# A change to a kernel

A Trainium2 kernel in Tile. Each change is traced through the code before it is run; then its result is given, and at the end why.

## The reference

~~~python
import math
import jax, jax.numpy as jnp
from jax import lax
import numpy as np
D_MODEL = 2048
BATCH = 1
SEQ = 256
DEPTH = 1
CHUNK = 64
N_MIXERS = 2
EPS = 1e-6
GLA_HEADS = 4
GLA_KEY_WIDTH = D_MODEL // 2
GLA_VAL_WIDTH = D_MODEL
GLA_DK = GLA_KEY_WIDTH // GLA_HEADS
GLA_DV = GLA_VAL_WIDTH // GLA_HEADS
GLA_GATE_RANK = 16
GLA_GATE_TEMP = 16.0
GLA_IN_WIDTH = 2 * GLA_KEY_WIDTH + 2 * GLA_VAL_WIDTH + GLA_GATE_RANK
S5_WIDTH = D_MODEL // 2
S5_GROUP = 16
S5_GROUPS = S5_WIDTH // S5_GROUP
S5_STATE = 64
S5_DT_MIN = 1e-3
S5_DT_MAX = 1e-1
S5_EIG_CLIP = -1e-4
MLP_HIDDEN = 4 * D_MODEL
kernel_name = "hybrid_gla_s5_stream_block"
def _rmsnorm(x, g):
    xf = x.astype(jnp.float32)
    y = xf * lax.rsqrt(jnp.mean(xf * xf, axis=-1, keepdims=True) + EPS)
    return (y * g.astype(jnp.float32)).astype(x.dtype)
def _gla_mixer(h, w_in, w_gate_up, b_gate, o_norm, w_out):
    bsz, seq, _ = h.shape
    nc = seq // CHUNK
    proj = h @ w_in
    q, k, v, r, g_low = jnp.split(
        proj,
        [GLA_KEY_WIDTH, 2 * GLA_KEY_WIDTH, 2 * GLA_KEY_WIDTH + GLA_VAL_WIDTH,
         2 * GLA_KEY_WIDTH + 2 * GLA_VAL_WIDTH], axis=-1)
    log_a = jax.nn.log_sigmoid((g_low @ w_gate_up + b_gate).astype(jnp.float32)) / GLA_GATE_TEMP
    def to_chunks(t, dh):
        return t.reshape(bsz, nc, CHUNK, GLA_HEADS, dh).transpose(1, 0, 3, 2, 4).astype(jnp.float32)
    qc = to_chunks(q, GLA_DK) * (GLA_DK ** -0.5)
    kc = to_chunks(k, GLA_DK)
    vc = to_chunks(v, GLA_DV)
    ac = to_chunks(log_a, GLA_DK)
    cum = jnp.cumsum(ac, axis=3)
    total = cum[:, :, :, -1:, :]
    k_dec = kc * jnp.exp(total - cum)
    chunk_decay = jnp.exp(total[:, :, :, 0, :])
    def step(state, xs):
        q_c, k_c, v_c, d_c = xs
        state = d_c[..., None] * state + jnp.einsum('bhck,bhcv->bhkv', k_c, v_c)
        return state, jnp.einsum('bhck,bhkv->bhcv', q_c, state)
    s0 = jnp.zeros((bsz, GLA_HEADS, GLA_DK, GLA_DV), jnp.float32)
    _, o = lax.scan(step, s0, (qc, k_dec, vc, chunk_decay))
    o = o * lax.rsqrt(jnp.mean(o * o, axis=-1, keepdims=True) + EPS) * o_norm.astype(jnp.float32)
    o = o.transpose(1, 0, 3, 2, 4).reshape(bsz, seq, GLA_VAL_WIDTH).astype(h.dtype)
    return (o * jax.nn.silu(r)) @ w_out
def _s5_mixer(h, w_in, lam_re, lam_im, log_dt, b_re, b_im, c_re, c_im, d_skip, w_out):
    bsz, seq, _ = h.shape
    u = (h @ w_in).astype(jnp.float32)
    ug = u.reshape(bsz, seq, S5_GROUPS, S5_GROUP)
    lr = jnp.minimum(lam_re.astype(jnp.float32), S5_EIG_CLIP)
    li = lam_im.astype(jnp.float32)
    dt = jnp.exp(log_dt.astype(jnp.float32))[:, None]
    mag = jnp.exp(lr * dt)
    ang = li * dt
    ab_re = mag * jnp.cos(ang)
    ab_im = mag * jnp.sin(ang)
    den = lr * lr + li * li
    nr = ab_re - 1.0
    f_re = (nr * lr + ab_im * li) / den
    f_im = (ab_im * lr - nr * li) / den
    br = b_re.astype(jnp.float32)
    bi = b_im.astype(jnp.float32)
    bb_re = f_re[..., None] * br - f_im[..., None] * bi
    bb_im = f_re[..., None] * bi + f_im[..., None] * br
    bu_re = jnp.einsum('gnc,blgc->blgn', bb_re, ug)
    bu_im = jnp.einsum('gnc,blgc->blgn', bb_im, ug)
    a_re = jnp.broadcast_to(ab_re, bu_re.shape)
    a_im = jnp.broadcast_to(ab_im, bu_im.shape)
    def combine(e1, e2):
        a1r, a1i, b1r, b1i = e1
        a2r, a2i, b2r, b2i = e2
        return (a2r * a1r - a2i * a1i,
                a2r * a1i + a2i * a1r,
                a2r * b1r - a2i * b1i + b2r,
                a2r * b1i + a2i * b1r + b2i)
    _, _, x_re, x_im = lax.associative_scan(combine, (a_re, a_im, bu_re, bu_im), axis=1)
    y = (jnp.einsum('gcn,blgn->blgc', c_re.astype(jnp.float32), x_re)
         - jnp.einsum('gcn,blgn->blgc', c_im.astype(jnp.float32), x_im))
    y = y.reshape(bsz, seq, S5_WIDTH) + d_skip.astype(jnp.float32) * u
    y = jax.nn.gelu(y).astype(h.dtype)
    val, gate = jnp.split(y @ w_out, 2, axis=-1)
    return val * jax.nn.sigmoid(gate)
def _sq_relu_mlp(h, w_up, w_down):
    a = jax.nn.relu(h @ w_up)
    return (a * a) @ w_down
def setup_inputs(seed: int = 0) -> dict:
    key = jax.random.key(seed)
    ks = jax.random.split(key, 24)
    n_gla = len(range(0, DEPTH, N_MIXERS))
    n_s5 = len(range(1, DEPTH, N_MIXERS))
    res_scale = (2 * DEPTH) ** -0.5
    def nrm(k, shape, scale):
        return jax.random.normal(k, shape, jnp.float32) * scale
    def gain(k, shape):
        return 1.0 + 0.02 * jax.random.normal(k, shape, jnp.float32)
    lam_im0 = math.pi * jnp.arange(S5_STATE, dtype=jnp.float32)
    return {
        'x': jax.random.normal(ks[0], (BATCH, SEQ, D_MODEL), jnp.float32),
        'gla_norm': gain(ks[1], (n_gla, D_MODEL)),
        'gla_w_in': nrm(ks[2], (n_gla, D_MODEL, GLA_IN_WIDTH), D_MODEL ** -0.5),
        'gla_w_gate_up': nrm(ks[3], (n_gla, GLA_GATE_RANK, GLA_KEY_WIDTH), GLA_GATE_RANK ** -0.5),
        'gla_b_gate': 1.0 + 0.1 * jax.random.normal(ks[4], (n_gla, GLA_KEY_WIDTH), jnp.float32),
        'gla_o_norm': gain(ks[5], (n_gla, GLA_DV)),
        'gla_w_out': nrm(ks[6], (n_gla, GLA_VAL_WIDTH, D_MODEL), GLA_VAL_WIDTH ** -0.5 * res_scale),
        's5_norm': gain(ks[7], (n_s5, D_MODEL)),
        's5_w_in': nrm(ks[8], (n_s5, D_MODEL, S5_WIDTH), D_MODEL ** -0.5),
        's5_lam_re': -0.5 + 0.01 * jax.random.normal(ks[9], (n_s5, S5_GROUPS, S5_STATE), jnp.float32),
        's5_lam_im': lam_im0 + 0.01 * jax.random.normal(ks[10], (n_s5, S5_GROUPS, S5_STATE), jnp.float32),
        's5_log_dt': jax.random.uniform(ks[11], (n_s5, S5_GROUPS), jnp.float32,
                                        minval=math.log(S5_DT_MIN), maxval=math.log(S5_DT_MAX)),
        's5_b_re': nrm(ks[12], (n_s5, S5_GROUPS, S5_STATE, S5_GROUP), (2 * S5_GROUP) ** -0.5),
        's5_b_im': nrm(ks[13], (n_s5, S5_GROUPS, S5_STATE, S5_GROUP), (2 * S5_GROUP) ** -0.5),
        's5_c_re': nrm(ks[14], (n_s5, S5_GROUPS, S5_GROUP, S5_STATE), (2 * S5_STATE) ** -0.5),
        's5_c_im': nrm(ks[15], (n_s5, S5_GROUPS, S5_GROUP, S5_STATE), (2 * S5_STATE) ** -0.5),
        's5_d': jax.random.normal(ks[16], (n_s5, S5_WIDTH), jnp.float32),
        's5_w_out': nrm(ks[17], (n_s5, S5_WIDTH, 2 * D_MODEL), S5_WIDTH ** -0.5 * res_scale),
        'mlp_norm': gain(ks[18], (DEPTH, D_MODEL)),
        'mlp_w_up': nrm(ks[19], (DEPTH, D_MODEL, MLP_HIDDEN), D_MODEL ** -0.5),
        'mlp_w_down': nrm(ks[20], (DEPTH, MLP_HIDDEN, D_MODEL), MLP_HIDDEN ** -0.5 * res_scale),
        'final_norm': gain(ks[21], (D_MODEL,)),
    }
def reference(x, gla_norm, gla_w_in, gla_w_gate_up, gla_b_gate, gla_o_norm, gla_w_out,
              s5_norm, s5_w_in, s5_lam_re, s5_lam_im, s5_log_dt, s5_b_re, s5_b_im,
              s5_c_re, s5_c_im, s5_d, s5_w_out, mlp_norm, mlp_w_up, mlp_w_down, final_norm):
    h = x
    for i in range(DEPTH):
        j = i // N_MIXERS
        if i % N_MIXERS == 0:
            h = h + _gla_mixer(_rmsnorm(h, gla_norm[j]), gla_w_in[j], gla_w_gate_up[j],
                               gla_b_gate[j], gla_o_norm[j], gla_w_out[j])
        else:
            h = h + _s5_mixer(_rmsnorm(h, s5_norm[j]), s5_w_in[j], s5_lam_re[j], s5_lam_im[j],
                              s5_log_dt[j], s5_b_re[j], s5_b_im[j], s5_c_re[j], s5_c_im[j],
                              s5_d[j], s5_w_out[j])
        h = h + _sq_relu_mlp(_rmsnorm(h, mlp_norm[i]), mlp_w_up[i], mlp_w_down[i])
    return _rmsnorm(h, final_norm)
_drawn_inputs = setup_inputs
def setup_inputs(seed=0):
    import zlib
    import numpy as np
    out = dict(_drawn_inputs(seed))
    spreads = {}
    factors = {'gla_norm': 3.213,
     'gla_b_gate': 2.736,
     'gla_o_norm': 6.637,
     'mlp_norm': 12.239,
     'final_norm': 7.629}
    for name, (base, spread) in spreads.items():
        noise = np.random.default_rng([zlib.crc32(name.encode()), seed]).standard_normal(out[name].shape)
        drawn = base * np.exp(spread * noise) if base else spread * noise
        out[name] = __import__('jax').numpy.asarray(drawn.astype(out[name].dtype))
    for name, factor in factors.items():
        out[name] = (out[name] * factor).astype(out[name].dtype)
    return out
~~~

## The kernel

This version passes the check below. Parts that the changes do not touch are left out, as marked.

~~~python
from collections import deque
from contextlib import ExitStack
import concourse.bass as bass
import concourse.tile as tile
from concourse import mybir
from concourse._compat import with_exitstack
from concourse.masks import make_identity
F32 = mybir.dt.float32
F32R = mybir.dt.float32r
AF = mybir.ActivationFunctionType
ALU = mybir.AluOpType
P = 128
T = 256
NT = T // P
D = 2048
KT = D // P
HEADS = 4
DK = 256
DV = 512
KEYW = HEADS * DK
RANK = 16
CHUNK = 64
GATE_TEMP = 16.0
HID = 8192
EPS = 1e-6
G = 1024
GT = 512
WMAX = G + RANK
SLOT = 1088
WRAP = 16
ROW = 320
OFF = 48
EVEN = 5
ROUNDS = HID // G
LEAD = 9
UP, RAWS, SUMS = 24, 24, 18
CYCLE = 2 * UP + RAWS + SUMS
WARM = 9
FINE = 3
SAME_V = (12, 14)
SAME_R = (2, 5), (5, 7)
SAME_O = (4, 6), (5, 7)
@with_exitstack
def tile_gla_mlp(ctx, tc, x, xt, cols, w_vg, w_in, w_gate, w_out, w_up, w_down, final_norm, out):
    nc = tc.nc
    const = ctx.enter_context(tc.tile_pool(name="const", bufs=1))
    tmp = ctx.enter_context(tc.tile_pool(name="tmp", bufs=2))
    st = ctx.enter_context(tc.tile_pool(name="st", bufs=4))
    turnp = ctx.enter_context(tc.tile_pool(name="turnp", bufs=1))
    mixer = ExitStack()
    later = mixer.enter_context(tc.tile_pool(name="later", bufs=2))
    mid = mixer.enter_context(tc.tile_pool(name="mid", bufs=1))
    vals = mixer.enter_context(tc.tile_pool(name="vals", bufs=2))
    wpool = mixer.enter_context(tc.tile_pool(name="wpool", bufs=5))
    acc_p = ctx.enter_context(tc.tile_pool(name="acc_p", bufs=6, space=bass.MemoryType.PSUM))
    aux_p = ctx.enter_context(tc.tile_pool(name="aux_p", bufs=2, space=bass.MemoryType.PSUM))
    def acc_banks(n):
        return [acc_p.tile([P, 512], F32, tag="acc", name="acc") for _ in range(n)]
    def aux_bank():
        return aux_p.tile([P, 512], F32, tag="aux", name="aux")
    side = deque()
    def pump(n=1):
        with tc.issue_after(last_hi[0].ins), tc.issue_after(last_lo[0].ins):
            for _ in range(n):
                if side:
                    side.popleft()()
    def flush():
        while side:
            side.popleft()()
    last_load, last_hi, last_lo = [None], [None], [None]
    def slots(off=0):
        return [wpool.tile([P, SLOT], F32R, tag=i, name=i)[:, off:] for i in ("hi", "lo")]
    def parts(raw, n, to, pieces=None):
        hi, lo = to
        for s in (slice(*p) for p in pieces or [(0, n)]):
            last_hi[0] = nc.scalar.copy(hi[:, s], raw[:, s])
            last_lo[0] = nc.vector.tensor_tensor(lo[:, s], raw[:, s], hi[:, s].bitcast(F32), op=ALU.subtract)
        return hi, lo
    raw_half = []
    def raw_pair():
        a = wpool.tile([P, 2 * WMAX], F32, tag="raw", name="raw", bufs=3)
        return a[:, :WMAX], a[:, WMAX:]
    def weights(src, n, pieces=None, room=None, skip=0, raw=None, off=0):
        to = room or slots(off)
        if raw is None:
            if not raw_half:
                raw_half.extend(raw_pair())
            raw = raw_half.pop(0)
        for s in (slice(*p) for p in pieces or [(0, n)]):
            dst = raw[:, s]
            if len(src.shape) == 3:
                dst = dst.rearrange("p (i c) -> p i c", i=2)
                last_load[0] = nc.sync.dma_start(out=dst, in_=src)
            else:
                last_load[0] = nc.sync.dma_start(out=dst, in_=src[:, s])
        return parts(raw, n, to, pieces or [(skip, n)])
    def halves(o, x, w, first, last):
        n = w.shape[-1]
        for c in range(0, n, T) if n % T == 0 else (0,):
            m = slice(c, c + T) if n % T == 0 else slice(0, n)
            nc.tensor.matmul(o[:, m], x, w[:, m], start=first and c == 0, stop=last, skip_group_check=True)
    def natural(row, source, n, cuts, pumps=1, ahead=None, order=range(KT)):
        acc = acc_banks(NT * len(cuts))
        acc = [acc[t * len(cuts) : (t + 1) * len(cuts)] for t in range(NT)]
        for step, kt in enumerate(order):
            wh, wl = weights(source(kt), n, ahead and ahead(kt))
            last = step == KT - 1
            for t in range(NT):
                sh, sl = (a[:, t * P : (t + 1) * P] for a in row(kt))
                terms = list(enumerate(((sh, wh), (sh, wl), (sl, wh))))
                places = list(enumerate(cuts))
                for i, (s, w), c, (lo, hi) in [(*x, *y) for y in places for x in terms] if last else [(*x, *y) for x in terms for y in places]:
                    halves(acc[t][c], s, w[:, lo:hi], step == 0 and i == 0, last and i == 2)
            if step < KT - 1:
                pump(pumps)
        return acc
    def turned(ah, al, w, c0, even=(0,)):
        acc = acc_banks(GT // P // 2)
        for kp in range(KT // 2):
            wh, wl = weights(w[2 * kp * P : 2 * (kp + 1) * P, c0 : c0 + GT].rearrange("(i p) c -> p i c", p=P), 2 * GT, off=0 if kp in even else OFF)
            for i in range(2):
                kt = 2 * kp + i
                for j in range(GT // P):
                    s = slice(i * GT + j * P, i * GT + (j + 1) * P)
                    o = acc[j // 2][:, j % 2 * T : (j % 2 + 1) * T]
                    for n, (u, m) in enumerate(((wh, ah), (wh, al), (wl, ah))):
# ... lines 127 to 133 left out
    HALF = [(0, 512), (512, 1024)]
    def rows(w, c0, n=G, r0=0):
        return lambda kt: w[r0 + kt * P : r0 + (kt + 1) * P, c0 : c0 + n]
    colt = const.tile([P, 44], F32, name="colt")
    nc.scalar.dma_start(out=colt, in_=cols)
    g1 = lambda kt: colt[:, kt : kt + 1]
    g2 = lambda kt: colt[:, KT + kt : KT + kt + 1]
    go = lambda i: colt[:, 2 * KT + i : 2 * KT + i + 1]
    bg = lambda i: colt[:, 2 * KT + 4 + i : 2 * KT + 5 + i]
    square = const.tile([P, T], F32, name="square")
    const.tile([P, 16], F32, name="pad")
    ones, ident = square[:, :P], square[:, P:]
    nc.vector.memset(ones, 1.0)
    warm = aux_bank()
    for _ in range(WARM):
        nc.tensor.matmul(warm[:, :P], ones, ones, start=True, stop=True)
    one = const.tile([P, 1], F32, name="one")
    nc.scalar.copy(one, ones[:, :1])
    make_identity(nc, ident)
    mhalf = const.tile([P, 1], F32, name="mhalf")
    nc.gpsimd.memset(mhalf, -0.5)
    zz = later.tile([P, 2, 8, T], F32, tag="C", name="zz")
    kab = later.tile([P, 2, 8, T], F32, tag="C", name="kab")
    xth, xtl = (
        turnp.tile([P, KT * ROW + 64], F32R, tag="A" + i, name="x" + i)[:, OFF : OFF + KT * ROW]
# ... lines 159 to 162 left out
    xe = mid.tile([P, 2, 2, T], F32R, tag="xe", name="xe")
    def plain_x(kt):
        return [a[:, kt, :T] for a in (xth, xtl)]
    def order_of(*moved):
        kts = [kt for kt in range(KT) if kt not in (EVEN, EVEN + 1)]
        for kt, i in zip((EVEN, EVEN + 1), moved):
            kts.insert(i, kt)
        return kts
    def row_x(kt):
        return [xe[:, kt - EVEN, i] for i in range(2)] if kt - EVEN in (0, 1) else plain_x(kt)
    def wrap_input(lo, hi):
        k = slice(lo, hi)
        nc.scalar.copy(xth[:, k, T : T + WRAP], xth[:, k, :WRAP].bitcast(F32))
        nc.vector.tensor_copy(xtl[:, k, T : T + WRAP], xtl[:, k, :WRAP].bitcast(F32))
    def from_bank(dst, bank):
        b = bank.rearrange("p (i t) -> p i t", i=2)
        nc.scalar.copy(dst[:, :, WRAP:T], b[:, :, : T - WRAP])
        nc.vector.tensor_copy(dst[:, :, :WRAP], b[:, :, T - WRAP :])
    xv = xt.rearrange("(kt p) t -> p kt t", p=P)
    xr = zz.rearrange("p a b t -> p (a b) t")
    cuts = [(0, 512), (512, 768), (768, WMAX)]
    x_done = [0]
    x_loads = {0: 1, 2: 4, 4: 6, 5: 8, 6: 12, 8: KT}
    nc.scalar.dma_start(out=xr[:, 1, :], in_=xv[:, 1, :])
    def input_tile(kt):
        if kt in x_loads:
            s = slice(x_done[0] if kt > 2 else kt, x_loads[kt])
            nc.sync.dma_start(out=xr[:, s, :], in_=xv[:, s, :])
            x_done[0] = x_loads[kt]
# ... lines 192 to 197 left out
        if kt - EVEN in (0, 1):
            nc.scalar.copy(xe[:, kt - EVEN, 0], xth[:, kt, :T].bitcast(F32))
            nc.vector.tensor_copy(xe[:, kt - EVEN, 1], xtl[:, kt, :T].bitcast(F32))
        return [(0, 256), (256, 512), (512, WMAX)] if kt == 0 else [(0, 512), (512, WMAX)] if kt < FINE else None
    h = const.tile([P, NT, D], F32, name="h")
    GR = 64 + RANK
    wgu = mid.tile([GR, KEYW], F32, tag="db", name="wgu")
    wgs = mid.tile([GR, KEYW + 64], F32R, tag="qt", name="wgs")[:, OFF : OFF + KEYW]
    r1 = const.tile([P, NT], F32, name="r1")
    r1k = const.tile([P, NT], F32, name="r1k")
    def clear_gate():
        nc.gpsimd.memset(wgu, 0.0)
        nc.gpsimd.memset(gn, 0.0)
    def load_h(t, half):
        c = slice(half * G, (half + 1) * G)
        with tc.issue_after(last_load[0].ins):
            nc.sync.dma_start(out=h[:, t, c], in_=x[t * P : (t + 1) * P, c])
    def load_gate():
        for p in (0, 32, 64):
            nc.scalar.dma_start(out=wgu[p : p + RANK, :], in_=w_gate)
    ms1 = st.tile([P, NT], F32, name="ms1")
    def rsqrt(dst, ms):
        nc.gpsimd.tensor_tensor(dst, ms, mhalf, op=ALU.pow)
    def token_ssq(t):
        nc.scalar.activation(
            kab[:, 0].rearrange("p b c -> p (b c)"), h[:, t, :], AF.Square,
            accum_out=ms1[:, t : t + 1],
        )
    def token_rsqrt():
        nc.vector.tensor_scalar(ms1, ms1, 1.0 / D, EPS, op0=ALU.mult, op1=ALU.add)
        for t in range(NT):
            rsqrt(r1[:, t : t + 1], ms1[:, t : t + 1])
        nc.vector.tensor_scalar(r1k, r1, DK ** -0.5, None, op0=ALU.mult)
    def split_gate():
        nc.scalar.copy(wgs, wgu)
        nc.vector.tensor_tensor(wgs[64:GR, :], wgu[64:GR, :], wgs[64:GR, :].bitcast(F32), op=ALU.subtract)
    nothing = lambda: None
    side.extend([clear_gate] + [nothing] * 4 + [load_gate] + [nothing] * 2 + [split_gate])
    side.extend([lambda t=t, c=c: load_h(t, c) for t in range(NT) for c in range(2)])
    side.extend([lambda: token_ssq(0), lambda: (token_ssq(1), token_rsqrt())])
    vh = vals.tile([P, NT, D], F32R, tag="B", name="vh")
    vl = vals.tile([P, NT, D], F32R, tag="B", name="vl")
    gn = mid.tile([P, NT, 96], F32, tag="gn", name="gn")[:, :, :GR]
    def put_v(bank, n, t, c0):
        nc.scalar.activation(vh[:, t, c0 : c0 + n], bank[:, :n], AF.Copy, scale=r1[:, t : t + 1])
        nc.vector.scalar_tensor_tensor(
            vl[:, t, c0 : c0 + n], bank[:, :n], r1[:, t : t + 1],
            vh[:, t, c0 : c0 + n].bitcast(F32), op0=ALU.mult, op1=ALU.subtract,
        )
    acc = natural(plain_x, rows(w_vg, 0, WMAX), WMAX, cuts, ahead=input_tile)
    flush()
    wrap_input(KT - 2, KT)
# ... lines 250 to 255 left out
    gt = mid.tile([GR, T], F32R, tag="gt", name="gt")
    db = None
    dq = mid.tile([P, 4, 8, 2], F32, tag="dq", name="dq")[:, 0]
# ... lines 259 to 262 left out
    def turn_gate():
        b = aux_bank()
        for t in range(NT):
            nc.tensor.transpose(b[:GR, t * P : (t + 1) * P], gn[:, t, :], ident)
        nc.scalar.copy(gt, b[:GR, :T])
        m = slice(32, 32 + RANK)
        nc.vector.tensor_tensor(gt[m, :], b[m, :T], gt[m, :].bitcast(F32), op=ALU.subtract)
    def gate_logits(i):
        b = aux_bank()
        for j in range(2):
            c = 2 * i + j
            nc.tensor.matmul(b[:, j * T : (j + 1) * T], wgs[:, c * P : (c + 1) * P], gt, start=True, stop=True)
        for j in range(2):
            c = 2 * i + j
            o = slice(c * T, (c + 1) * T)
            s = b[:, j * T : (j + 1) * T]
            nc.scalar.activation(z0[:, o], s, AF.Abs, bias=bg(c))
            nc.vector.tensor_scalar(z1[:, o], s, bg(c), 0.0, op0=ALU.add, op1=ALU.min)
    def part(i):
        return slice(i * KEYW, (i + 1) * KEYW), slice(4 * i, 4 * i + 4)
    def gate_exp():
        nc.scalar.activation(z0, z0, AF.Exp, scale=-1.0)
    def gate_ln():
        nc.scalar.activation(z0, z0, AF.Ln, bias=1.0)
    def gate_log(i):
        o, _ = part(i)
        nc.vector.tensor_tensor(z1[:, o], z1[:, o], z0[:, o], op=ALU.subtract)
    def gate_scan(c):
        for lo, hi, before in ((0, P, 0.0), (T - CHUNK, T, 0.0), (P, T - CHUNK, zz[:, 0, c, T - 1 :])):
            nc.vector.tensor_tensor_scan(
                zz[:, 0, c, lo:hi], ones[:, : hi - lo], zz[:, 1, c, lo:hi], before, op0=ALU.mult, op1=ALU.add
            )
    def gate_spans(i):
        _, c = part(i)
        end = z0c[:, c, 1:3, CHUNK - 1 :].to_broadcast([P, 4, 2, P])
        nc.vector.tensor_tensor(z1v[:, c], end, z0v[:, c], op=ALU.subtract)
    def gate_spans_even():
        nonlocal db
        db = mid.tile([P, 8, 2, CHUNK], F32, tag="db", name="db")
        end = z0c[:, :, 0::3, CHUNK - 1 :].to_broadcast([P, 8, 2, CHUNK])
        nc.vector.tensor_tensor(db, end, z0c[:, :, 0::3, :], op=ALU.subtract)
    def gate_decays():
        nc.scalar.activation(z1, z1, AF.Exp, scale=1.0 / GATE_TEMP)
    def gate_decays_even():
        nc.scalar.activation(db, db, AF.Exp, scale=1.0 / GATE_TEMP)
        nc.scalar.activation(dq, z0v[:, :, 1, CHUNK - 1 :: CHUNK], AF.Exp, scale=1.0 / GATE_TEMP)
# ... lines 309 to 315 left out
    for g in gate:
        side.extend([g, nothing])
    def decay_k(c):
        kc = kab[:, 0, c].rearrange("p (b s) -> p b s", b=4)
        kb = kab[:, 1, c, :P].rearrange("p (b s) -> p b s", b=2)
        nc.vector.tensor_tensor(kb, kc[:, 0::3], db[:, c], op=ALU.mult)
        nc.vector.tensor_tensor(kab[:, 0, c], kab[:, 0, c], zz[:, 1, c], op=ALU.mult)
    for half in range(2):
        acc = turned(*xts, w_in, KEYW + half * GT, even=(0,) if half else (2,))
        for b in range(2):
            c0 = 4 * half + 2 * b
            from_bank(kab[:, 0, c0 : c0 + 2], acc[b])
    side.extend([lambda c=c: decay_k(c) for c in range(8)])
    QW = T + 3 * CHUNK
    qt = mid.tile([P, 8, QW], F32, tag="qt", name="qt")
    def extend_q(c):
        nc.scalar.copy(qt[:, c, T : T + CHUNK], qt[:, c, CHUNK:P])
        nc.vector.tensor_tensor(
            qt[:, c, T + CHUNK :].rearrange("p (b s) -> p b s", b=2),
            qt[:, c, P:T].rearrange("p (b s) -> p b s", b=2),
            dq[:, c, :].unsqueeze(2).to_broadcast([P, 2, CHUNK]),
            op=ALU.mult,
        )
    for half in range(2):
        acc = turned(*xts, w_in, half * GT, even=())
        for b in range(2):
            c0 = 4 * half + 2 * b
            from_bank(qt[:, c0 : c0 + 2], acc[b])
        side.extend([lambda c=c: extend_q(c) for c in range(4 * half, 4 * half + 4)])
    at = later.tile([P, 2, HEADS, 3 * P + 64], F32R, tag="C", name="at")
    ath, atl = ([at[:, i, hd, OFF : OFF + 3 * P] for hd in range(HEADS)] for i in range(2))
    def scores(hd):
        ba, bb = aux_bank(), aux_bank()
        c0 = 2 * hd
        def mm(o, k, q):
            for c in range(2):
                nc.tensor.matmul(o, kab[:, k[0], c0 + c, k[1] : k[1] + P], q(qt[:, c0 + c]), start=c == 0, stop=c == 1)
# ... lines 353 to 355 left out
        a_h, a_l = ath[hd], atl[hd]
        first, last = slice(0, CHUNK), slice(CHUNK, P)
        for t, parts, b, src, dst, n in (
            (0, slice(0, P), ba, CHUNK, CHUNK, 3 * CHUNK),
            (0, first, bb, P, 0, CHUNK),
            (1, slice(0, P), bb, 0, T, CHUNK),
            (1, last, bb, T - CHUNK, T + CHUNK, CHUNK),
        ):
            o = slice(dst, dst + n)
            nc.scalar.activation(a_h[parts, o], b[parts, src : src + n], AF.Copy, scale=r1[parts, t : t + 1])
            nc.vector.scalar_tensor_tensor(
# ... lines 367 to 369 left out
        for a in (a_h, a_l):
            nc.gpsimd.memset(a[last, :CHUNK].bitcast(F32), 0.0)
            nc.gpsimd.memset(a[first, T + CHUNK :].bitcast(F32), 0.0)
    side.extend([lambda: None] + [lambda hd=hd: scores(hd) for hd in range(HEADS)])
    acc = natural(row_x, rows(w_in, 3 * KEYW), G, HALF, order=order_of(*SAME_V))
    flush()
# ... lines 376 to 378 left out
    on = later.tile([P, NT, D], F32, tag="C", name="on")
    def attend(hd, t):
        o = aux_bank()
        blocks = [(0, 0)] if t == 0 else [(0, P), (1, T)]
        vs = slice(hd * DV, (hd + 1) * DV)
        n = 0
        for src, lo in blocks:
# ... lines 386 to 389 left out
        ss = st.tile([P, 1], F32, tag="oss", name="oss")
        sq = tmp.tile([P, DV], F32, tag="t512", name="sq", bufs=3)
        nc.scalar.activation(sq, o, AF.Square, scale=r1k[:, t : t + 1], accum_out=ss)
        nc.vector.tensor_scalar(ss, ss, 1.0 / DV, EPS, op0=ALU.mult, op1=ALU.add)
        rs = st.tile([P, 1], F32, tag="ors", name="ors")
        rsqrt(rs, ss)
        nc.vector.tensor_scalar(on[:, t, vs], o, r1k[:, t : t + 1], rs, op0=ALU.mult, op1=ALU.mult)
    side.extend([lambda: None] + [lambda hd=hd, t=t: attend(hd, t) for hd in range(HEADS) for t in range(NT)])
    oth = otl = None
    def gate_out(acc, c0):
        for t in range(NT):
            for c in range(2):
                lo = c0 + 512 * c
                s = tmp.tile([P, 512], F32, tag="t512", name="sr", bufs=3)
                nc.scalar.activation(s, acc[t][c], AF.Silu, scale=r1[:, t : t + 1])
                nc.vector.tensor_tensor(on[:, t, lo : lo + 512], on[:, t, lo : lo + 512], s, op=ALU.mult)
    def turn(src, row, gain, q):
        b = aux_bank()
        for i in range(2):
            kt = 2 * q + i
            for t in range(NT):
                nc.tensor.transpose(b[:, i * T + t * P : i * T + (t + 1) * P], src[:, t, kt * P : (kt + 1) * P], ident)
        for i in range(2):
            kt = 2 * q + i
            s = b[:, i * T : (i + 1) * T]
            dh, dl = row(kt)
            nc.scalar.activation(dh, s, AF.Copy, scale=gain(kt))
            nc.vector.scalar_tensor_tensor(dl, s, gain(kt), dh.bitcast(F32), op0=ALU.mult, op1=ALU.subtract)
    acc = natural(row_x, rows(w_in, 4 * KEYW), G, HALF, order=order_of(*SAME_R[0]))
    flush()
    gate_out(acc, 0)
    oth, otl = (vals.tile([P, KT * T + 128], F32R, tag="B", name="ot" + i) for i in "hl")
    def row_o(kt):
        c = kt * T + (OFF if kt < EVEN else 64 if kt < EVEN + 2 else OFF + 64)
        return [a[:, c : c + T] for a in (oth, otl)]
    gain_o = lambda kt: go(kt % 4)
    two = lambda *a: [lambda q=q: (turn(*a, q), turn(*a, q + 1)) for q in (0, 2, 4, 6)]
    turns = two(on, row_o, gain_o)
    side.extend([nothing, turns[0], nothing, turns[1]])
    acc = natural(row_x, rows(w_in, 5 * KEYW), G, HALF, order=order_of(*SAME_R[1]))
    flush()
    gate_out(acc, G)
    side.extend([turns[2], nothing, turns[3]])
    hs = const.tile([P, NT, 4], F32, name="hs")
    def add_h(acc, c0):
        for t in range(NT):
            for c in range(2):
                lo = c0 + 512 * c
                nc.vector.tensor_tensor(h[:, t, lo : lo + 512], acc[t][c], h[:, t, lo : lo + 512], op=ALU.add)
    def ssq_h(c0):
        for t in range(NT):
            for c in range(2):
                lo = c0 + 512 * c
                sq = tmp.tile([P, 512], F32, tag="t512", name="sq", bufs=3)
                nc.scalar.activation(sq, h[:, t, lo : lo + 512], AF.Square, accum_out=hs[:, t, lo // 512 : lo // 512 + 1])
    acc = natural(row_o, rows(w_out, 0), G, HALF, order=order_of(*SAME_O[0]))
    flush()
    add_h(acc, 0)
    hth, htl = (turnp.tile([P, KT * ROW + 64], F32R, tag="A" + i, name="h" + i) for i in "hl")
    turned_h = [hth, htl]
    hth, htl = (a[:, : KT * T].rearrange("p (k t) -> p k t", t=T) for a in turned_h)
    row_h = lambda kt: [a[:, kt, :] for a in (hth, htl)]
    turns = two(h, row_h, g2)
    side.extend([nothing, turns[0], nothing, turns[1]])
    side.append(lambda: ssq_h(0))
    acc_o = natural(row_o, rows(w_out, G), G, HALF, order=order_of(*SAME_O[1]))
    flush()
    mixer.close()
    mlp = ctx.enter_context(tc.tile_pool(name="mlp", bufs=1, reuse_waits="tile"))
    def room_for(n, name, dtype=F32):
        return mlp.tile([P, n], dtype, tag=name, name=name)
    SLOTS, PLACE = 3, 2 * G + 64
    raw_u = [room_for(2 * G, f"rawu{i}") for i in range(2)]
    slot = [[room_for(PLACE, f"{x}{i}", F32R) for x in ("high", "low")] for i in range(SLOTS)]
    raw_d = [room_for(2 * G, f"rawd{i}") for i in range(2)]
    sums = room_for(6 * T, "sums").rearrange("p (f b c) -> p f b c", f=3, b=2)
    sums_to = [room_for(6 * T, "sums" + i, F32R).rearrange("p (f b c) -> p f b c", f=3, b=2) for i in "hl"]
    kept = room_for(12 * T, "kept").rearrange("p (c f s) -> p c f s", c=4, f=3)
    flat_forms = room_for(2 * G, "forms")
    forms = flat_forms.rearrange("p (b f s) -> p b f s", b=2, f=8)
    FORMS = 7
    spare = [a[:, KT * T :] for a in turned_h]
    acts = [
        [
            [(spare[i] if n == b == 0 else room_for(FORMS * P + (OFF if n + b + i == 4 else 64), f"act{n}{b}{i}", F32R))[:, OFF : OFF + FORMS * P] for i in range(2)]
            for b in range(2)
        ]
        for n in range(3)
    ]
    acts = [[[a.rearrange("p (f s) -> p f s", f=FORMS) for a in y] for y in x] for x in acts]
    S3, S1, S2, S4, A12, A11, A22, A21 = range(8)
    r2 = const.tile([P, NT], F32, name="r2")
    r2row = square
    plan = []
    def at(time, run):
        plan.append((time, len(plan), run))
    T0 = 2 * UP * LEAD
    cycle = lambda d: T0 + CYCLE * d
    DOUBLES = ROUNDS * D // G * 4
    SUMMED = DOUBLES - 8
    LAST_CYCLE = DOUBLES - LEAD
    def up_time(u):
        return 2 * UP * u if u < LEAD else cycle(u - LEAD)
    def down_time(d):
        return cycle(d) + (2 * UP if d < LAST_CYCLE else 0)
    def sums_time(d):
        return cycle(d) + 2 * UP + RAWS
    def plain_time(j):
        return cycle(SUMMED - 1) + RAWS + UP * j + (SUMS if j > 1 else 0)
    X_STEPS = G // P
    def scale2():
        ssq_h(G)
        ms2 = st.tile([P, NT], F32, name="ms2")
        nc.vector.reduce_sum(ms2, hs, axis=mybir.AxisListType.X)
        nc.vector.tensor_scalar(ms2, ms2, 1.0 / D, EPS, op0=ALU.mult, op1=ALU.add)
        for t in range(NT):
            rsqrt(r2[:, t : t + 1], ms2[:, t : t + 1])
    def scale2_row():
        b = aux_bank()
        for t in range(NT):
            d = tmp.tile([P, P], F32, tag="t512", name="diag", bufs=3)
            nc.vector.tensor_scalar(d, ident, r2[:, t : t + 1], None, op0=ALU.mult)
            nc.tensor.matmul(b[:, t * P : (t + 1) * P], ones, d, start=True, stop=True)
        nc.scalar.copy(r2row, b[:, :T])
    def fold():
        v = h[:, 1].rearrange("p (c i s) -> p c i s", c=4, i=2)
        nc.vector.tensor_tensor(v[:, :, 1], v[:, :, 1], v[:, :, 0], op=ALU.add)
    banks = []
    at(-2, lambda: add_h(acc_o, G))
    at(-1, lambda: banks.extend(acc_banks(6)))
    for q, time in zip(range(4, 8), (26, 40, 74, 88)):
        at(time, lambda q=q: turn(h, row_h, g2, q))
    at(100, scale2)
    at(135, scale2_row)
    at(137, lambda: banks.__setitem__(slice(0, 0), [aux_bank(), aux_bank()]))
    at(150, fold)
    at(150, lambda: nc.gpsimd.memset(kept[:, :, 0], 0.0))
    UP_LOAD, UP_HI, UP_LO = 120, 75, 56
    chunks = []
    done = set()
    def chunk(key, hi, lo, end, load, raw):
        chunks.append((hi, len(chunks), key, lo, end, load, raw))
    def place_chunks():
        ends = []
        for n, (hi, _, key, lo, end, load, raw) in enumerate(sorted(chunks)):
            assert n < SLOTS or ends[n - SLOTS] <= hi, (key, hi, ends[n - SLOTS])
            ends.append(end)
            size = raw.shape[-1]
            off = OFF if key[0] == "u" else 0
            cuts = [(0, 0, size)] if off == 0 else [(0, 0, G), (G, OFF + G, G)] if key[1] in SAME else [(0, OFF, size)]
            to = [[s[:, o : o + c] for _, o, c in cuts] for s in slot[n % SLOTS]]
            from_raw = [raw[:, o : o + c] for o, _, c in cuts]
            parts_of[key] = [x[0] if len(x) == 1 else x for x in to]
            def high(key=key, to=to, raw=from_raw):
                assert ("raw", key) in done
                for o, i in zip(to[0], raw):
                    nc.scalar.copy(o, i)
                done.add(("hi", key))
            def low(key=key, to=to, raw=from_raw):
                assert ("hi", key) in done
                for o, i, x in zip(to[1], raw, to[0]):
                    nc.vector.tensor_tensor(o, i, x.bitcast(F32), op=ALU.subtract)
                done.add(("lo", key))
            at(hi, high)
            at(lo, low)
            if load:
                at(load[0], lambda f=load[1], key=key: (f(), done.add(("raw", key))))
    parts_of = {}
    SAME = (3, *range(LEAD + 1, DOUBLES, 8))
    group_banks = {}
    for u in range(DOUBLES):
        p = up_time(u)
        g, kq = divmod(u, 4)
        raw = raw_u[u % 2]
        def load(raw=raw, g=g, kq=kq):
            for i in range(2):
                r0 = (4 * kq + 2 * i) * P
                src = w_up[r0 : r0 + 2 * P, g * GT : (g + 1) * GT].rearrange("(i p) c -> p i c", p=P)
                nc.sync.dma_start(out=raw[:, i * G : (i + 1) * G].rearrange("p (i c) -> p i c", i=2), in_=src)
        chunk(("u", u), p - UP_HI, p - UP_LO, p + 2 * UP, (p - UP_LOAD, load), raw)
        def run(i, u=u, g=g, kq=kq):
            if kq == i == 0:
                assert len(banks) >= 2, u
                group_banks[g] = [banks.pop(0), banks.pop(0)]
            assert ("lo", ("u", u)) in done
            wh, wl = (x[i // 2] if isinstance(x, list) else x[:, i // 2 * G : (i // 2 + 1) * G] for x in parts_of["u", u])
            kt = 4 * kq + i
            for j in range(GT // P):
                s = slice(i % 2 * GT + j * P, i % 2 * GT + (j + 1) * P)
                o = group_banks[g][j // 2][:, j % 2 * T : (j % 2 + 1) * T]
                for n, (w, m) in enumerate(((wh, hth), (wh, htl), (wl, hth))):
                    nc.tensor.matmul(
                        o, w[:, s], m[:, kt], start=kt == 0 and n == 0 and j % 2 == 0,
                        stop=kt == KT - 1 and n == 2, skip_group_check=True,
                    )
        for i in range(4):
            at(p + UP // 2 * i, lambda i=i, run=run: run(i))
    GROUPS = HID // GT
    sub = lambda o, x, y: nc.vector.tensor_tensor(o, x, y, op=ALU.subtract)
    def scaled(g, b):
        s = tmp.tile([P, 2, T], F32, tag="t512", name="su", bufs=3)
        bank = group_banks[g][b]
        nc.vector.scalar_tensor_tensor(
            s, bank.rearrange("p (i t) -> p i t", i=2), 0.0, r2row.unsqueeze(1).to_broadcast([P, 2, T]),
            op0=ALU.max, op1=ALU.mult,
        )
        banks.append(bank)
        done.add(("su", g, b))
        nc.scalar.activation(
            forms[:, b, A12:].rearrange("p (t i) s -> p i t s", t=2), s.rearrange("p i (t s) -> p i t s", t=2), AF.Square
        )
    def differ(g):
        assert ("su", g, 1) in done
        f = forms
        sub(f[:, :, S3 : S1 + 1], f[:, :, A21:].to_broadcast([P, 2, 2, P]), f[:, :, A11 : A22 + 1])
        sub(f[:, :, S2], f[:, :, A11], f[:, :, S1])
        sub(f[:, :, S4], f[:, :, A12], f[:, :, S2])
    def span(g):
        return slice(0, FORMS) if g < GROUPS - 2 else slice(A12, A21 + 1)
    def act_part(g, b, i):
        n = span(g).stop - span(g).start
        return acts[g % 3][b][i][:, :n]
    def act_high(g, b):
        assert g < 3 or ("sums", 8 * ((g - 3) // 2) + 6 + (g - 3) % 2) in done
        nc.scalar.copy(act_part(g, b, 0), forms[:, b, span(g)])
    def act_low(g, b):
        sub(act_part(g, b, 1), forms[:, b, span(g)], act_part(g, b, 0).bitcast(F32))
        done.add(("act", g, b))
    for g in range(GROUPS):
        u = 4 * g + 3
        e = up_time(u) + 2 * UP
        for i in range(2):
            at(e + 6 + i, lambda g=g, b=i: scaled(g, b))
        steps = [lambda g=g: differ(g)] + [lambda g=g, b=b, f=f: f(g, b) for b in range(2) for f in (act_high, act_low)]
        if u < LEAD:
            times = (e + 24, e + 33, e + 42, e + 43, e + 54)
        else:
            c = lambda n: cycle(u - LEAD + n)
            if g % 2 == 0:
                times = (c(1) + 54, c(2) + 33, c(2) + 54, c(3) + 33, c(3) + 54)
            else:
                times = (c(0) + 66, c(1) + 33, c(1) + 54, c(2) + 33, c(2) + 54)
        if g >= GROUPS - 2:
            steps, times = steps[1:], (e + 46, e + 56, e + 57, e + 67)
        for time, run in zip(times, steps):
            at(time, run)
    PASS = [(c if r % 2 == 0 else 3 - c) for r in range(ROUNDS - 1) for c in range(4)]
    starts = [d for d in range(SUMMED) if d == 0 or d % 2 == 0 and PASS[d // 2] != PASS[d // 2 - 1]]
    first_of = {}
    for d in starts:
# ... lines 640 to 642 left out
    def home(c, name):
        cs = slice(c * GT, (c + 1) * GT)
        return {B32: h[:, 0, cs], B74: h[:, 1, cs], B16: kept[:, c, 1:].rearrange("p f s -> p (f s)"), B50: kept[:, c, 0]}[name]
    def width(name):
        return slice(0, T if name == B50 else GT)
    def fill(d, name):
        bank = banks.pop(0)
        acc[d, name] = bank
        c = PASS[d // 2]
        if first_of[c] == d and name == B16:
            return
        written.add((d, name))
        nc.scalar.copy(bank[:, width(name)], home(c, name))
    def empty(d, name, last):
        assert ("sums" if name in (B16, B74) else "raws", last) in done
        bank = acc[d, name]
        nc.scalar.copy(home(PASS[d // 2], name), bank[:, width(name)])
        banks.append(bank)
    def visit(d):
        return max(s for s in starts if s <= d)
    for n, d in enumerate(starts):
        t = cycle(d)
        if n == 0:
            for name in (B32, B16, B50, B74):
# ... lines 667 to 678 left out
    for n, name in enumerate((B32, B50, B16, B74)):
        at(t + 4 * n + 2, lambda name=name: empty(starts[-1], name, SUMMED - 1))
    left, right = slice(0, T), slice(T, GT)
    def product(d, name, o, a, w):
        s = visit(d)
        bank = acc[s, name]
        fresh = (s, name) not in written
        written.add((s, name))
        for i, (x, y) in enumerate(((0, 0), (0, 1), (1, 0))):
            nc.tensor.matmul(
                bank[:, o], a[x], w[y], start=fresh and i == 0, stop=d + 1 in starts + [SUMMED] and i == 2,
                skip_group_check=True,
            )
    def stationary(d, b, f):
        g = 2 * (d // 8) + d % 2
        assert ("act", g, b) in done, (d, b)
        return [acts[g % 3][b][i][:, f] for i in range(2)]
    def raws(d):
        assert ("lo", ("d", d)) in done
        for b in range(2):
            w = [x.rearrange("p (b f c) -> p b f c", b=2, f=4)[:, b] for x in parts_of["d", d]]
            for f, name, o, a in ((3, B16, left, A11), (1, B32, right, A12), (0, B32, left, S4), (2, B50, left, S1)):
                product(d, name, o, stationary(d, b, a), [x[:, f] for x in w])
        done.add(("raws", d))
    def summed(d):
        assert ("sums", "lo", d) in done
        for f, name, o, a in ((0, B16, right, S2), (1, B74, right, A22), (2, B74, left, S3)):
            for b in range(2):
                product(d, name, o, stationary(d, b, a), [s[:, f, b] for s in sums_to])
        done.add(("sums", d))
    add = lambda o, x, y: nc.vector.tensor_tensor(o, x, y, op=ALU.add)
    def down(d):
# ... lines 711 to 714 left out
        def load():
            r0 = r * G + half * GT
            src = w_down[r0 : r0 + GT, c * GT : (c + 1) * GT].rearrange("(i p) c -> p i c", p=P)
            nc.sync.dma_start(out=raw.rearrange("p (i c) -> p i c", i=4), in_=src)
            nc.gpsimd.dma_start(out=view[:, :, 1, left], in_=view[:, :, 1, right], accum_op=ALU.add)
        chunk(("d", d), p - 67, p - 50, p + RAWS, (p - (143 if d > 1 else 230), load), raw)
        def adds():
            assert d == 0 or ("sums", "lo", d - 1) in done
            add(sums[:, 0], view[:, :, 1, left], view[:, :, 0, left])
            add(sums[:, 1], sums[:, 0], view[:, :, 0, right])
            sub(sums[:, 2], sums[:, 0], view[:, :, 1, right])
        def high(f):
            assert d == 0 or ("sums", d - 1) in done
            nc.scalar.copy(sums_to[0][:, f], sums[:, f])
        def low():
            sub(sums_to[1], sums, sums_to[0].bitcast(F32))
            done.add(("sums", "lo", d))
        at(p - 68, adds)
        at(q - 74, lambda: high(slice(0, 2)))
        at(q - 65, lambda: high(2))
        at(q - 54, low)
        at(p, lambda: raws(d))
        at(q, lambda: summed(d))
    for d in range(SUMMED):
        down(d)
    def combine(c):
        e = kept[:, c]
        sub(e[:, 2], e[:, 1], e[:, 2])
        sub(e[:, 0], e[:, 0], e[:, 2])
        sub(e[:, 2], e[:, 2], h[:, 1, c * GT : c * GT + T])
        for t in range(NT):
            o = h[:, t, c * GT : (c + 1) * GT].rearrange("p (i s) -> p i s", i=2)
            add(o, o, e[:, 0 : t + 2 : t + 1])
    for c in range(4):
        at(plain_time(c + 3) + 12, lambda c=c: combine(c))
    fb = raw_d[0]
    at(plain_time(0) + 30, lambda: nc.scalar.dma_start(out=fb, in_=final_norm.unsqueeze(0).to_broadcast([P, D])))
    last_banks = []
    def plain_act(kt, t):
        g, k = GROUPS - 2 + kt // 4, kt % 4
        assert ("act", g, k // 2) in done
        return [acts[g % 3][k // 2][i][:, 2 * t + k % 2] for i in range(2)]
    LAST, ROOM = 6, 2
    def plain_source(j):
        half, kt = divmod(j, X_STEPS)
        r0 = (ROUNDS - 1) * G + kt * P
        return w_down[r0 : r0 + P, half * G : (half + 1) * G]
    for j in range(0, X_STEPS, 2):
        p = plain_time(j)
        raw = raw_u[j // 2 % 2]
        def load(raw=raw, j=j):
            for i in range(2):
                nc.sync.dma_start(out=raw[:, i * G : (i + 1) * G], in_=plain_source(j + i))
        chunk(("p", j), p - 60, p - 42, p + 2 * UP, (p - 110, load), raw)
        def run(j=j):
            if j == 0:
                last_banks.extend(banks.pop(0) for _ in range(4))
            assert ("lo", ("p", j)) in done
            for k in range(j, j + 2):
                w = [x[:, k % 2 * G : (k % 2 + 1) * G] for x in parts_of["p", j]]
                for t in range(NT):
                    a = plain_act(k, t)
                    for i, (x, y) in enumerate(((0, 0), (0, 1), (1, 0))):
                        for c in range(2):
                            halves(last_banks[2 * t + c], a[x], w[y][:, c * GT : (c + 1) * GT], k == 0 and i == 0, k == X_STEPS - 1 and i == 2)
        at(p, run)
    place_chunks()
    with tc.manual_schedule():
        for _, _, run in sorted(plan, key=lambda x: x[:2]):
            run()
    hf = [flat_forms, raw_d[1]]
    fs = const.tile([P, NT, 6], F32, name="fs")
    n_fs = [0] * NT
    def take(bank, t, lo, n):
        add(h[:, t, lo : lo + n], bank, h[:, t, lo : lo + n])
    def finish(t, lo, n):
        sq = tmp.tile([P, 512], F32, tag="t512", name="sqf", bufs=3)
        nc.scalar.activation(sq[:, :n], h[:, t, lo : lo + n], AF.Square, accum_out=fs[:, t, n_fs[t] : n_fs[t] + 1])
        n_fs[t] += 1
        nc.vector.tensor_tensor(hf[t][:, lo : lo + n], h[:, t, lo : lo + n], fb[:, lo : lo + n], op=ALU.mult)
    for t in range(NT):
        for c in range(2):
            take(last_banks[2 * t + c], t, c * GT, GT)
            banks.append(last_banks[2 * t + c])
    side.extend([lambda t=t, c=c: finish(t, 512 * c, 512) for t in range(NT) for c in range(2)])
    cuts = [HALF, [(0, 512), (512, 768), (768, 1024)]]
    acc = [[banks.pop(0) for _ in cuts[t]] for t in range(NT)]
    room = turned_h[1][:, : KT * T].rearrange("p (i k c) -> p i k c", i=2, k=ROOM)
    def last_step(kt, w, t, c):
        lo, hi = cuts[t][c]
        a = plain_act(kt, t)
        for i, (x, y) in enumerate(((0, 0), (0, 1), (1, 0))):
            halves(acc[t][c], a[x], w[y][:, lo:hi], kt == 0 and i == 0, kt == X_STEPS - 1 and i == 2)
    held = []
    taken = len(chunks)
    for kt in range(X_STEPS):
        k = kt - X_STEPS + ROOM
        piece = slice(kt % 2 * G, (kt % 2 + 1) * G)
        to = [room[:, i, k, :] for i in range(2)] if k >= 0 else [s[:, piece] for s in slot[(taken + kt // 2) % SLOTS]]
        w = weights(plain_source(X_STEPS + kt), G, room=to, raw=raw_u[kt // 2 % 2][:, piece])
        if kt < X_STEPS - LAST:
            for t in range(NT):
                for c in range(len(cuts[t])):
                    last_step(kt, w, t, c)
            pump()
        else:
            held.append((kt, w))
    flush()
    for t in range(NT):
        for c, (lo, hi) in enumerate(cuts[t]):
            for kt, w in held:
                last_step(kt, w, t, c)
            if hi == G:
                some = st.tile([P, 1], F32, tag="some", name="some")
# ... lines 829 to 832 left out
        sf = st.tile([P, 1], F32, tag="sf", name="sf")
        nc.vector.tensor_scalar(sf, fs[:, t, n_fs[t] - 1 : n_fs[t]], 1.0 / D, some, op0=ALU.mult, op1=ALU.add)
        rf = st.tile([P, 1], F32, tag="rf", name="rf")
        rsqrt(rf, sf)
        for on_act, lo, hi in ((0, 0, 512), (1, 1280, 1664), (0, 512, 1024), (1, 1664, 2048), (0, 1024, 1280)):
            s = hf[t][:, lo:hi]
            if on_act:
                nc.scalar.activation(s, s, AF.Copy, scale=rf)
            else:
                nc.vector.tensor_scalar(s, s, rf, None, op0=ALU.mult)
            (nc.scalar if on_act else nc.sync).dma_start(out=out[t * P : (t + 1) * P, lo:hi], in_=s)
def kernel(**inputs):
    import numpy as _np
# ... lines 846 to 849 left out
    def of(name):
        return _np.asarray(inputs[name])
# ... lines 852 to 869 left out
    for name, a in given.items():
        a = _np.ascontiguousarray(a)
        arrays[f"in_{name}"] = a
        args.append(nc.dram_tensor(f"in_{name}", a.shape, _mybir.dt.from_np(a.dtype), kind="ExternalInput").ap())
    args.append(nc.dram_tensor("out_0", (T, D), _mybir.dt.float32, kind="ExternalOutput").ap())
# ... lines 875 to 879 left out
~~~

## The check

Each version is built for the chip and then run in the instruction-level simulator with its race detector on. The run must end, and the outputs must be finite and agree with the reference within bounds. A version can fail by a data race, a semaphore race, a deadlock, NaN or inf, wrong values, a read of memory that it has not written, or a refusal by the build. The simulator fills memory that was never written with NaN and refuses most reads of bytes that still belong to an earlier tile. Tile gives a tile its slot at its first write; tiles of one tag take their slots in the order in which the code first writes them, while other ready work may be reordered; a deadlock over slots is found when the kernel is built.

## Change 1, to the kernel above

~~~diff
--- before.py
+++ after.py
@@ -38,8 +38,8 @@
 WARM = 9
 FINE = 3
 SAME_V = (12, 14)
-SAME_R = (2, 5), (5, 7)
-SAME_O = (4, 6), (5, 7)
+SAME_R = (2, 5), (4, 6)
+SAME_O = (3, 5), (4, 6)
 @with_exitstack
 def tile_gla_mlp(ctx, tc, x, xt, cols, w_vg, w_in, w_gate, w_out, w_up, w_down, final_norm, out):
     nc = tc.nc
@@ -487,18 +487,16 @@
     cycle = lambda d: T0 + CYCLE * d
     DOUBLES = ROUNDS * D // G * 4
     SUMMED = DOUBLES - 8
-    LAST_CYCLE = DOUBLES - LEAD
     def up_time(u):
         return 2 * UP * u if u < LEAD else cycle(u - LEAD)
     def down_time(d):
-        return cycle(d) + (2 * UP if d < LAST_CYCLE else 0)
+        return cycle(d) + 2 * UP
     def sums_time(d):
         return cycle(d) + 2 * UP + RAWS
     def plain_time(j):
-        return cycle(SUMMED - 1) + RAWS + UP * j + (SUMS if j > 1 else 0)
+        return cycle(SUMMED - 1) + UP * j + (RAWS + SUMS if j > 1 else 0)
     X_STEPS = G // P
     def scale2():
-        ssq_h(G)
         ms2 = st.tile([P, NT], F32, name="ms2")
         nc.vector.reduce_sum(ms2, hs, axis=mybir.AxisListType.X)
         nc.vector.tensor_scalar(ms2, ms2, 1.0 / D, EPS, op0=ALU.mult, op1=ALU.add)
@@ -517,11 +515,12 @@
     banks = []
     at(-2, lambda: add_h(acc_o, G))
     at(-1, lambda: banks.extend(acc_banks(6)))
-    for q, time in zip(range(4, 8), (26, 40, 74, 88)):
-        at(time, lambda q=q: turn(h, row_h, g2, q))
-    at(100, scale2)
-    at(135, scale2_row)
-    at(137, lambda: banks.__setitem__(slice(0, 0), [aux_bank(), aux_bank()]))
+    at(14, turns[2])
+    at(50, turns[3])
+    at(70, lambda: ssq_h(G))
+    at(112, scale2)
+    at(180, scale2_row)
+    at(182, lambda: banks.__setitem__(slice(2, 2), [aux_bank(), aux_bank()]))
     at(150, fold)
     at(150, lambda: nc.gpsimd.memset(kept[:, :, 0], 0.0))
     UP_LOAD, UP_HI, UP_LO = 120, 75, 56
@@ -535,8 +534,12 @@
             assert n < SLOTS or ends[n - SLOTS] <= hi, (key, hi, ends[n - SLOTS])
             ends.append(end)
             size = raw.shape[-1]
-            off = OFF if key[0] == "u" else 0
-            cuts = [(0, 0, size)] if off == 0 else [(0, 0, G), (G, OFF + G, G)] if key[1] in SAME else [(0, OFF, size)]
+            if key == ("p", 4):
+                cuts = [(0, OFF, G), (G, G + 64, G)]
+            elif key[0] != "u":
+                cuts = [(0, 0, size)]
+            else:
+                cuts = [(0, 0, G), (G, OFF + G, G)] if key[1] in SAME else [(0, OFF, size)]
             to = [[s[:, o : o + c] for _, o, c in cuts] for s in slot[n % SLOTS]]
             from_raw = [raw[:, o : o + c] for o, _, c in cuts]
             parts_of[key] = [x[0] if len(x) == 1 else x for x in to]
@@ -555,7 +558,7 @@
             if load:
                 at(load[0], lambda f=load[1], key=key: (f(), done.add(("raw", key))))
     parts_of = {}
-    SAME = (3, *range(LEAD + 1, DOUBLES, 8))
+    SAME = (2, 4, *range(LEAD + 1, DOUBLES, 8))
     group_banks = {}
     for u in range(DOUBLES):
         p = up_time(u)
@@ -771,7 +774,7 @@
                 last_banks.extend(banks.pop(0) for _ in range(4))
             assert ("lo", ("p", j)) in done
             for k in range(j, j + 2):
-                w = [x[:, k % 2 * G : (k % 2 + 1) * G] for x in parts_of["p", j]]
+                w = [x[k % 2] if isinstance(x, list) else x[:, k % 2 * G : (k % 2 + 1) * G] for x in parts_of["p", j]]
                 for t in range(NT):
                     a = plain_act(k, t)
                     for i, (x, y) in enumerate(((0, 0), (0, 1), (1, 0))):
~~~

### Trace

1. Hunks in order.
- `SAME_R`, `SAME_O`: only the `order` given to `natural`, hence the kt sequence over `xe`/`xth` and `oth`/`otl`.
- Times: `LAST_CYCLE` is gone. `down_time(55)` moves from cycle(55) to cycle(55)+48, and `plain_time(0)` from cycle(55)+24 to cycle(55). `scale2` loses `ssq_h(G)`.
- Start of the plan: `turns[2]` and `turns[3]` replace four `turn` calls, `ssq_h(G)` runs at 70, `scale2` at 112, `scale2_row` at 180. The two aux banks enter `banks` at index 2, at time 182.
- `place_chunks`: ("p", 4) is placed in two pieces. `SAME` becomes (2, 4, 10, 18, ...).
- The plain `run` accepts a list of pieces.

2. Orders. `order_of` drops 5 and 6 and reinserts them. (3, 5) gives 0,1,2,5,3,6,4,7,8,...; (4, 6) gives 0,1,2,3,5,4,6,7,.... Both are permutations of 16, and `start`/`stop` go by `step`. Is any `oth` row read before it is written? In the first w_out pass `turns[2]` (kt 8–11) is pumped after step 0 and `turns[3]` (kt 12–15) after step 2. kt 8 is read at step 8. Rows 0–7 were flushed before. Closed.

3. Which `turns` does the plan see? The last assignment is `turns = two(h, row_h, g2)`, with arguments bound in `a` and `q=q`. So `turns[2]` is q = 4, 5 (kt 8–11) and `turns[3]` is q = 6, 7 (kt 12–15). Up chunk u=2 reads kt 8 at 96, and u=3 reads kt 12 at 144. The writes are at 14 and 50. Their source columns 1024–2047 of `h` are finished by `add_h(acc_o, G)` at -2.

4. `ident` is `square[:, P:]` and `r2row = square`. Is `ident` needed after the overwrite? The last transposes are at 50. `scale2_row` at 180 builds both `d` tiles and their matmuls before `nc.scalar.copy(r2row, b[:, :T])`. The first reader of `r2row` is `scaled(0, 0)` at 192+6 = 198. The order holds, by 18 units.

5. `hs`: columns 0–1 come from `ssq_h(0)`, flushed before; columns 2–3 from `ssq_h(G)` at 70. `reduce_sum` is at 112. `fold` rewrites `h[:, 1]` at 150, after the turns (14, 50) and the sums of squares (70). No value changes.

6. Aux slots (two). The four turns use and finish four aux tiles, and `scale2_row` one more. The two permanent ones are created at 182 and first written by a later group. No printed aux tile follows, and every earlier one has all its accesses emitted before. No slot cycle.

7. `banks`. At -1: a1..a6. Group 0 pops a1, a2 at time 0. At 182 the list is a3,a4,x0,x1,a5,a6. Group 1 (u=4, time 192) pops a3, a4. At 198/199 a1, a2 return. Group 2 (u=8, time 384) pops x0, x1. At 390/391 a3, a4 return, giving a5,a6,a1,a2,a3,a4.

8. Does the new order reach the written-bits? `fill` writes a bank by `nc.scalar.copy`, and `product` then uses `start=fresh`, false after a fill. By the Trainium skill on PSUM, such a matmul adds only where the bit is set, and ScalarE writes do not set it. The aux banks are suspect: `scale2_row` starts twice in one bank, the second start clearing the bits of the first 128 columns, so a fill there would be overwritten in part.
But group 2 takes x0, x1 first. Its kt=0 start at j even and the following j odd write all 512 columns, so every bit is set before these banks can serve a fill. The first fill times are left out (lines 667–678); the printed `t = cycle(d)` is 432 for d=0, after 384. From there the fills pop a5,a6,a1,a2, the same four as before the change.

9. Bits of a5, a6: each acc slot's last users are full-width naturals (`HALF`), whose `halves` write both 256-column halves. A B50 bank is never started, so its bits stay set; a first-visit B16 bank starts on the left and the right is written by `summed`. Closed.

10. The end, relative to cycle(55). Chunks as (hi, end): d53 (-199, -108), u63 (-165, -42), d54 (-109, -18), p0 (-60, 48), d55 (-19, 72), p2 (30, 138), p4 (78, 186), p6 (126, 234). The assert compares with three back: p0 against d53, -108 ≤ -60; d55 against u63, -42 ≤ -19; p2 against d54, -18 ≤ 30; p4 against p0, 48 ≤ 78; p6 against d55, 72 ≤ 126. All hold. 124 chunks remain, so the tail begins in slot 1, after p2.

11. Raw buffers. p0 loads `raw_u[0]` at -110, and u62's low read is at -236. p2 loads `raw_u[1]` at -20, after u63's low at -146. p4 loads at 28, after p0's low at -42; p6 at 76, after p2's low at 48. d55 loads at -95, while d53's last raw read is at -182. `fb` in `raw_d[0]` is now loaded at 30; even d55's reads end at -2, so neither assignment of the raw halves hurts (the line choosing `raw` is left out).

12. `done` for d55: adds at -20 need low(54), at -72. The first `high` at -2 needs summed(54), at -18. raws at 48 need lo at -2; summed at 72 needs sums lo at 18. `stationary(55)` uses g=13 in `acts[1]`, which no later group overwrites. p0 uses g=14, b=0, whose acts were written after cycle(50)+94. g=15 is written from 4 to 25 and first used by p4 at 138.

13. Four banks for p0 at time 0: group 15 returns its pair at -36/-35, and only visit 54's four accumulators should remain out. Lines 667–678 hold the emptying of visit 52 and are not seen. The final `empty` runs at t+2, t+6, t+10, t+14. In the passing version B16 (t+10) follows summed(55) at 72, so t+2 is at least 64, after the new raws at 48, provided t does not hang on `plain_time(0)`, which is unseen.

14. ("p", 4): pieces lie at 48–1072 and 1088–2112, and `PLACE` is 2112. `zip(to[0], raw)` pairs them with raw 0–1024 and 1024–2048, and `x[k % 2]` takes piece 0 for k=4 and piece 1 for k=5. u in `SAME` uses 0–1024 and 1072–2096, with `x[i // 2]`. Every element read was written. The tail rewrites slot 2 at 0–2048 after p4's `run` in the code, an overlap that Tile tracks.

15. Weighing. No printed place fails. The riskiest access is the accumulator fill after the reordered `banks`; `start=kt == 0 and n == 0 and j % 2 == 0` in group 2 closes it, with the fill order of step 8. What remains is a left-out line that uses `LAST_CYCLE` or `plain_time(0)`, which would be a refusal by the build. A pass is forecast.

Verdict before the run: it passes the check (chance of passing: 88 in 100).

### Result

The version passed the check. It also gave the right result on a Trainium2 chip.

## Why change 1 passed

A near version gave wrong values:

~~~text
output 0 (1, 256, 2048): relative error 2.501e-02 (under 2e-2 is asked for); farthest at (0, 76, 293): -0.6941336989402771 for 2.2419748306274414
~~~

From that version to this one:

~~~diff
--- before.py
+++ after.py
@@ -521,5 +521,5 @@
     at(112, scale2)
     at(180, scale2_row)
-    at(182, lambda: banks.extend([aux_bank(), aux_bank()]))
+    at(182, lambda: banks.__setitem__(slice(2, 2), [aux_bank(), aux_bank()]))
     at(150, fold)
     at(150, lambda: nc.gpsimd.memset(kept[:, :, 0], 0.0))
~~~

The easiest place to break is the order of `banks`. `fill` seeds a bank with `nc.scalar.copy`, and `product` then runs with `start=fresh` false. By the skill page on PSUM, ScalarE leaves the written-bits alone, and a matmul without a start overwrites where a bit is clear. Used aux banks have such columns: in `scale2_row`, the second `start=True` clears the whole bank and sets only its own 128 columns. The transposes of `turns[3]` likely do the same (their flags are not printed).

`slice(2, 2)` gives a3,a4,x0,x1,a5,a6 at 182. Group 1 pops a3,a4 and group 2 pops x0,x1. Group 2's `start=kt == 0 and n == 0 and j % 2 == 0`, with the odd j after it, sets all 512 columns. The first visit takes a5,a6,a1,a2.

With `banks.extend`, group 2 takes a5,a6, so the visit at d=0 pops x0 for B32 and x1 for B16. B32 is filled from `h[:, 0, cs]`, and its seed is lost where bits are clear. The message fits: token 76, column 293 lies in `h[:, 0]`, c=0, right half. B16 is not filled on a first visit. The earlier kernel put x0,x1 at index 0, so group 1 took them.

The trace in hindsight. The forecast was right, and step 8 decided it: it named the fill over clear bits, and step 7's list shows group 2 taking x0,x1 first. The near version's wrong values confirm that risk. Step 8 names only the first 128 columns as cleared; the start also clears columns 256 to 511. Steps 8 and 13 leaned on left-out lines 667–678 for fill and empty times. The pass settles that doubt, the unseen use of `LAST_CYCLE` or `plain_time(0)`, and the raw choice in step 11.

To carry over. When a change reorders a pool of PSUM banks, follow each bank to its next user: one seeded by ScalarE with values other than 0 and then accumulated without a start needs the written-bits set by an earlier matmul, and not cleared since, over all the columns it accumulates on.
